# A change to a kernel

A Trainium2 kernel in raw Bass. Each change is traced through the code before it is run; then its result is given, and at the end why.

## The inputs

From the reference program:

~~~python
D_MODEL = 1024
BATCH = 1
SEQ = 512
DEPTH = 1
CHUNK = 64
Q_BLOCK = 128
MEM_TOKENS = 256
D_MIX = D_MODEL
RWKV_HEAD = 64
RWKV_WIDTH = D_MIX // 2
RWKV_HEADS = RWKV_WIDTH // RWKV_HEAD
DECAY_LORA = 64
AAA_LORA = 64
GATE_LORA = 128
RWKV_COLS = 3 * RWKV_WIDTH + DECAY_LORA + AAA_LORA + GATE_LORA
GN_EPS = 64e-5
DIFF_WIDTH = D_MIX - RWKV_WIDTH
DIFF_HEADS = 4
DIFF_VDIM = DIFF_WIDTH // DIFF_HEADS
DIFF_QKDIM = DIFF_VDIM // 2
DIFF_COLS = 3 * DIFF_WIDTH
D_IN_TOTAL = RWKV_COLS + DIFF_COLS
MEM_HEADS = 4
MEM_HEAD_DIM = D_MODEL // MEM_HEADS
D_FF = 4 * D_MODEL
RMS_EPS = 1e-5
NEG_INF = -1e30
DEPTH_2 = 2
HEAD_DIM = 128
EPS = 1e-6
N_HEADS_A = 4
A_WIDTH = N_HEADS_A * HEAD_DIM
IDX_HEADS = 8
IDX_DIM = 64
IDX_TOPK_MAX = 256
N_HEADS_B = 4
GLA_DK = 64
GLA_DV = 128
GLA_GATE_RANK = 16
GLA_TAU = 16.0
B_WIDTH = N_HEADS_B * GLA_DV
N_HEADS_C = 8
C_WIDTH = N_HEADS_C * HEAD_DIM
SB_QBLOCK = 128
ROPE_THETA = 500000.0
ROPE_FRACTION = 4
D_FF_2 = 4 * D_MODEL
def setup_inputs(seed=0):
    out = dict(first_inputs(seed))
    for name, value in second_inputs(seed + 1).items():
        if name != "x":
            out[name + "_2"] = value
    return out
def setup_inputs(seed=0):
    import zlib
    import numpy as np
    out = dict(_drawn_inputs(seed))
    spreads = {}
    factors = {'a0': 2.705,
     'k_k': 2.719,
     'lnx_b': 4.222,
     'norm_mem_w': 6.081,
     'norm_src_w': 4.614,
     'gq_a_2': 8.0,
     'gk_a_2': 8.0,
     'g_gla_2': 6.909,
     'gq_c_2': 8.0,
     'gk_c_2': 8.0}
    for name, (base, spread) in spreads.items():
        noise = np.random.default_rng([zlib.crc32(name.encode()), seed]).standard_normal(out[name].shape)
        drawn = base * np.exp(spread * noise) if base else spread * noise
        out[name] = __import__('jax').numpy.asarray(drawn.astype(out[name].dtype))
    for name, factor in factors.items():
        out[name] = (out[name] * factor).astype(out[name].dtype)
    return out
~~~

## The kernel

This version passes the check below. Parts that the changes do not touch are left out, as marked.

~~~python
from contextlib import ExitStack
import math
import numpy as np
import concourse.bass as bass
from concourse import mybir
F32 = mybir.dt.float32
F32R = mybir.dt.float32r
ACT = mybir.ActivationFunctionType
ALU = mybir.AluOpType
AX = mybir.AxisListType
P = 128
S = 512
KT = 8
TT = S // P
# ... lines 15 to 18 left out
NEG = -1.0e30
# ... lines 20 to 57 left out
def constants():
# ... lines 59 to 68 left out
    def rope(name, head, width):
        rot = width // 4
        half = rot // 2
        inv = np.power(500000.0, -np.arange(half, dtype=np.float32) * 2.0 / rot).astype(np.float32)
        ang = t.astype(np.float32)[None, :] * inv[:, None]
        cos, sin, m = np.ones((P, S)), np.zeros((P, S)), np.zeros((P, P))
        for base in range(0, P, width):
            for j in range(half):
                cos[base + j] = cos[base + half + j] = np.cos(ang[j])
                sin[base + j] = sin[base + half + j] = np.sin(ang[j])
                m[base + half + j, base + j] = -1.0
                m[base + j, base + half + j] = 1.0
        put("cos_" + name, cos)
        put("sin_" + name, sin)
        put("rope_" + name, m)
# ... lines 84 to 107 left out
        self.sems, self.own, self.n, self.latest = sems, own, {}, None
    def inc(self, name=None):
        name = name or self.own
        self.n[name] = self.n.get(name, 0) + 1
        self.latest = (self.sems[name], self.n[name])
        return self.sems[name], 1
def build(nc, x_d, mem_d, w_d, c_d, v_d, out_d, stop=None):
    ctx = ExitStack()
    with ctx:
# ... lines 117 to 125 left out
        HN, (HNR,) = sb_both("HN", [P, KT, S])
# ... lines 127 to 129 left out
        NA = 61
        AR, AR_PARTS = sb_both("AR", [P, NA, S])
        C = sb("C", [P, N_CONST])
        V = sb("V", [P, N_VEC])
        SM = sb("SM", [P, 192])
        PB = [ctx.enter_context(nc.psum_tensor(f"PB{i}", [P, S], F32)) for i in range(8)]
        names = ["w_used", "w_round", "w_split", "x_hi", "x_lo", "hid_sq", "hid_hi", "half_h", "act_step", "dve_step", "pool_step", "stage", "x_in", "mem_in", "c_in", "v_in", "stored",
                 "norm_h", "norm_sq", "norm_acc", "norm_ms", "norm_rs", "norm_out",
                 "ev_act", "ev_dve", "lora_in", "kk_sq", "bonus_in", "prep_mm", "prep_act", "prep_dve",
                 "sig_ready", "a_ready", "kkln_in", "kk_rs", "cs_ready", "exp_ready", "exp_used", "lam_in", "lam_mm", "lam_exp",
                 "sc_mm", "sc_max", "sc_exp", "prob", "tr_mm", "tr_ev", "pv_mm", "o_ev",
                 "on_sq", "on_mm", "on_rs", "on_out",
                 "ch_in", "ch_tr", "ch_trev", "ch_aq", "ch_aqev", "ch_t0", "ch_t0ev", "lv_x", "lv_xev", "lv_y", "lv_yev",
                 "w1_mm", "w1_ev", "kv_mm", "g_ev", "sa_mm", "sa_ev", "gu_mm", "y_mm", "y_ev",
                 "gn_in", "gn_mm", "gn_c", "gn_sq", "gn_rs", "mix_out",
# ... lines 145 to 151 stand in the diff
        def cst(name, a=0, b=None):
            o, n = CO[name]
            return C[:, o + a:o + (n if b is None else b)]
        def vec(name, a=0, b=None):
            o, n = VO[name]
            return V[:, o + a:o + (n if b is None else b)]
        def sc(name):
            return cst("scalars", SC[name], SC[name] + 1)
        flat = AR[:, :, :].rearrange("p a n -> p (a n)")
# ... lines 161 to 181 left out
        PIPE = 3
# ... lines 183 to 186 left out
        def nmax(i, m=0, n=1):
            return SM[:, 48 + 2 * (i % 4) + m:48 + 2 * (i % 4) + m + n]
        def psum_of(i, m=0, n=1):
            return SM[:, 56 + 2 * (i % 4) + m:56 + 2 * (i % 4) + m + n]
        def recip(i, m=0, n=1):
            return SM[:, 64 + 2 * (i % 4) + m:64 + 2 * (i % 4) + m + n]
        def tile(t):
            return slice(t * P, (t + 1) * P)
        def pk(a, n=1, w=None):
            return AR[:, a:a + n, :].rearrange("p a (h n) -> p (a h) n", n=w)
        AQ, BQ = pk(41, 4, 256), pk(45, 4, 256)
# ... lines 198 to 215 left out
        SPLIT_NO = {name: n for n, name in enumerate(SPLITS)}
        def x_full(x, k):
            return MN[:, k, :] if x == "src" else MO[:, k, :] if x == "mo" else HN[:, k, :]
        def x_hi(x, k):
            return MNH[:, k, :] if x == "src" else arr(SPLITS[x][k], SPLITS[x][k] + 1)[:, 0, :]
        def x_lo(x, k):
            return MNL[:, k, :] if x == "src" else arr(24 + k, 25 + k)[:, 0, :] if x == "mo" else HNR[:, k, :]
# ... lines 223 to 238 stand in the diff
        GQS, GCS = SM[:, 121:122], SM[:, 122:123]
# ... lines 240 to 245 stand in the diff
        CQ, CK, CV = AR[:, 0:8, :], AR[:, 8:16, :], AR[:, 16:24, :]
        CL, CN, CPR = (AR[:, a:a + 4, :] for a in (24, 28, 32))
        CR, CPT, CSQ, CRS = (AR[:, a:a + 2, :] for a in (36, 38, 40, 42))
        def PT_of(name):
            return {"diff": PT, "mem": MPT, "A": APT, "C": CPT}[name]
# ... lines 251 to 266 left out
        def _(pool):
            def split_unit(i, j):
# ... lines 269 to 272 left out
                pool.tensor_tensor(WH[:, j % 2, :], w, ones, ALU.mult).then_inc(sems["w_round"], 1)
# ... lines 274 to 276 left out
            ones = cst("ones", 0, 1).to_broadcast([P, KT * P])
# ... lines 278 to 284 left out
        def _(act):
# ... lines 286 to 291 left out
            def f(out, in_, func, **k):
                return act.activation(out, in_, func, **k)
            def rstd(n, eps, w=S):
                act.wait_ge(sems["norm_ms"], n + 1)
                f(LN[:, 0:w], PB[4][:, 0:w], ACT.Ln, scale=1.0 / 1024, bias=sc(eps)).then_inc(*A.inc())
                act.wait_ge(*A.latest)
                f(RS[:, 0:w], LN[:, 0:w], ACT.Exp, scale=-0.5).then_inc(*A.inc("norm_rs"))
# ... lines 299 to 355 left out
            def tr_evac(name, j, n, bank=0):
                b = BASE[name]
                act.wait_ge(sems["tr_mm"], b + j + 1)
                if j >= 2:
                    act.wait_ge(sems["pv_mm"], b + j - 1)
                f(PT_of(name)[:, j % 2, 0:n * P], PB[bank][:, 0:n * P], ACT.Copy).then_inc(*A.inc("tr_ev"))
# ... lines 362 to 464 left out
            def mlp(n, nxt, eps):
                for half in range(2):
                    done = 32 * n + 16 * half
                    up = UNIT[f"up{n}{'ab'[half]}"]
                    def hidden_tile(i, j):
# ... lines 470 to 474 left out
                        act.activation(RL[:, j % 2, :], RL[:, j % 2, :], ACT.Square).then_inc(sems["hid_sq"], 1)
                        act.wait_ge(sems["hid_sq"], i * 4 + (done + j + 1))
                        hi = MAH[:, i * 4 + j, :] if isinstance(i, int) else MAH[:, bass.ds(i * 4 + j, 1), :].rearrange("p a n -> p (a n)")
                        act.activation(hi, RL[:, j % 2, :], ACT.Copy).then_inc(sems["hid_hi"], 1)
# ... lines 479 to 486 left out
                for k in range(KT):
                    act.wait_ge(sems["norm_h"], RES[nxt] + k + 1)
                    f(SQ[:, k, :], H[:, k, :], ACT.Square).then_inc(*A.inc("norm_sq"))
# ... lines 490 to 494 left out
            for k in range(KT):
                act.wait_ge(sems["norm_out"], N_FINAL * KT + k + 1)
                f(SQ[:, k, :], H[:, k, :], ACT.Square).then_inc(*A.inc("norm_sq"))
# ... lines 498 to 500 left out
            def ev2(i, out, scale=1.0, func=ACT.Copy):
                act.wait_ge(sems["w_used"], UNIT["i_q"] + i + 1)
                f(out, PB[i % 2][:, :], func, scale=scale).then_inc(*A.inc("ev_act"))
            def head_rstd(j, bank, out, done, nm, nr):
# ... lines 505 to 507 left out
                f(out, PB[bank][:, :], ACT.Ln, scale=1.0 / P, bias=sc("eps2")).then_inc(*A.inc())
                act.wait_ge(*A.latest)
                f(out, out, ACT.Exp, scale=-0.5).then_inc(*A.inc(nr))
            for i in range(30):
                dst, s_ = ((IQ[:, i, :], 1.0) if i < 4 else (IK, 1.0) if i == 4 else (MISC, 1.0) if i == 5 else
                           (GQ[:, i - 6, :], 0.125) if i < 8 else (GK[:, i - 8, :], 1.0) if i < 10 else
                           (QA[:, i - 10, :], 1.0) if i < 14 else (KA[:, i - 14, :], 1.0) if i < 18 else
                           (VA[:, i - 18, :], 1.0) if i < 22 else (GV[:, i - 22, :], 1.0) if i < 26 else
                           (OG[:, i - 26, :], 1.0))
                if i < 26:
# ... lines 518 to 524 stand in the diff
                    act.wait_ge(*A.latest)
# ... lines 526 to 564 stand in the diff
            steps = STEPS["A"]
            b = BASE["A"]
            for i in range(len(steps) + PIPE):
                if i < len(steps):
                    w = (steps[i][1] + 1) * P
# ... lines 570 to 583 stand in the diff
            act.preload_act_table_set("natural_log")
            for k in range(KT):
                act.wait_ge(sems["norm_h"], RES[N_FFN0] + k + 1)
                f(SQ[:, k, :], H[:, k, :], ACT.Square).then_inc(*A.inc("norm_sq"))
            end_stage()
            rstd(N_FFN0, "eps2")
            round_x("mlp1", N_FFN0)
            mlp(1, N_MIX1, "eps2")
            round_x("c", N_MIX1)
            for i in range(25):
                if i < 24:
                    act.wait_ge(sems["w_used"], UNIT["c_q"] + i + 1)
                    dst = CQ[:, i, :] if i < 8 else CK[:, i - 8, :] if i < 16 else CV[:, i - 16, :]
                    f(dst, PB[i % 4][:, :], ACT.Copy).then_inc(*A.inc("ev_act"))
                    if i < 16:
# ... lines 599 to 601 left out
                        f(CSQ[:, i % 2, :], dst, ACT.Square).then_inc(*A.inc("c_sq"))
# ... lines 603 to 607 left out
            for r in range(pairs + 3):
# ... lines 609 to 614 left out
                for i, w in new:
                    act.wait_ge(*A.latest)
                    f(CL[:, i % 4, 0:w], CL[:, i % 4, 0:w], ACT.Exp, scale=-1.0).then_inc(*A.inc("c_exp"))
                for j in (2 * r - 2, 2 * r - 1):
                    if 0 <= j < len(steps):
# ... lines 620 to 623 left out
                        f(CPR[:, j % 4, 0:w], CN[:, j % 4, 0:w], ACT.Exp).then_inc(*A.inc("c_prob"))
                for i, w in new:
                    act.wait_ge(sems["c_exp"], i + 1)
                    f(CL[:, i % 4, 0:w], CL[:, i % 4, 0:w], ACT.Ln, bias=sc("one")).then_inc(*A.inc("c_l"))
# ... lines 628 to 630 left out
                for j in (2 * r - 6, 2 * r - 5):
                    if j >= 0:
                        h, t = steps[j]
                        act.wait_ge(sems["pv_mm"], b + j + 1)
                        f(HN[:, h, tile(t)], PB[2 + j % 2][:, 0:P], ACT.Copy).then_inc(*A.inc("o_ev"))
# ... lines 636 to 646 left out
        def _(dve):
# ... lines 648 to 653 left out
            def tt(out, a, b, op):
                return dve.tensor_tensor(out, a, b, op)
            def stt(out, a, scalar, b, op0, op1):
                return dve.scalar_tensor_tensor(out, a, scalar, b, op0, op1)
            def ts(out, a, s1, s2, op0, op1=None):
                if op1 is None:
                    return dve.tensor_scalar(out, a, s1, None, op0)
                return dve.tensor_scalar(out, a, s1, s2, op0, op1)
# ... lines 662 to 715 left out
                dve.wait_ge(sems["ev_act"], m + 1)
# ... lines 717 to 805 left out
            for t in range(TT):
# ... lines 807 to 810 left out
                for n in range(8):
                    dve.wait_ge(sems["ch_aq"], 10 * t + n + 1)
                    h = 4 * (n % 4 // 2) + n % 2
                    dst = AQ if n < 4 else BQ
# ... lines 815 to 851 left out
            for p in range(4):
# ... lines 853 to 857 left out
                tt(HN[:, p, :], HN[:, p, :], GT[:, p, :], ALU.mult).then_inc(*D.inc("mix_out"))
# ... lines 859 to 868 left out
            for i in range(len(steps) + 1):
                if i < len(steps):
                    dve.wait_ge(sems["sc_mm"], BASE["mem"] + i + 1)
                    rd(nmax(i), PB[4 + i % 2][:, 0:MEM], ALU.max, negate=True).then_inc(*D.inc("sc_max"))
                if i:
                    j = i - 1
                    dve.wait_ge(sems["sc_exp"], EXPB["mem"] + j + 1)
                    dve.reciprocal(recip(j), psum_of(j)).then_inc(*D.inc())
                    dve.wait_ge(*D.latest)
                    ts(MPR[:, j % 2, 0:MEM], MPR[:, j % 2, 0:MEM], recip(j), None, ALU.mult).then_inc(*D.inc("prob"))
# ... lines 879 to 890 left out
            ts(GQS, vec("gq_a"), P ** -0.5, None, ALU.mult).then_inc(*D.inc())
            ts(GCS, vec("gq_c"), P ** -0.5, None, ALU.mult).then_inc(*D.inc())
            def rope(j):
                kind = "i" if j < 5 else "a"
                x = rope_plane(j)
                dve.wait_ge(sems["rope_mm"], j + 1)
                tt(T1, PB[3][:, :], cst("sin_" + kind), ALU.mult).then_inc(*D.inc())
                tt(x, x, cst("cos_" + kind), ALU.mult).then_inc(*D.inc())
                dve.wait_ge(*D.latest)
                tt(x, x, T1, ALU.add).then_inc(*D.inc("rope_ev"))
            for j in range(5):
                rope(j)
                if j == 4:
                    dve.wait_ge(sems["iw_tr"], 1)
                    ts(IW, PB[2][:, :].rearrange("p (t n) -> p t n", n=P)[:, :, 32:40], 8 ** -0.5, None, ALU.mult, None)\
                        .then_inc(*D.inc("iw_ev"))
            for p in range(2):
                dve.wait_ge(sems["gate_mm"], p + 1)
                ts(GE[0][:, p, :], PB[4 + p][:, :], vec("b_gate", p, p + 1), None, ALU.add).then_inc(*D.inc("gate_in"))
            dve.wait_ge(sems["gate_ln"], 1)
            stt(GB, GE[0], 0.0, GE[1], ALU.min, ALU.subtract).then_inc(*D.inc())
            dve.wait_ge(*D.latest)
            for p in range(2):
# ... lines 914 to 1011 stand in the diff
                else:
                    dve.wait_ge(*D.latest)
                    for p in range(2):
                        e = t * P + P - 1
                        stt(GSH[:, t + 1, p * P:(p + 1) * P], GSH[:, t, p * P:(p + 1) * P], GEB[:, p, e:e + 1], PB[bank][:, o + p * P:o + (p + 1) * P], ALU.mult, ALU.add)\
                            .then_inc(*D.inc("sh_ev" if p else None))
            for h in range(4):
                dve.wait_ge(sems["go_rs"], h + 1)
                stt(HN[:, 4 + h, :], PB[4 + h][:, :], vec("g_gla"), GSQ[:, h, :], ALU.mult, ALU.mult).then_inc(*D.inc("go_ev"))
            dve.wait_ge(*D.latest)
            for h in range(4):
                tt(HN[:, 4 + h, :], HN[:, 4 + h, :], OG[:, h, :], ALU.mult).then_inc(*D.inc("gla_out"))
            steps = STEPS["A"]
            for i in range(len(steps) + 1):
# ... lines 1026 to 1035 stand in the diff
                        tt(pb[:, 0:w], pb[:, 0:w], SCORE[:, t, 0:w], ALU.add).then_inc(*D.inc())
                    dve.wait_ge(*D.latest)
                    rd(nmax(i), pb[:, 0:w], ALU.max, negate=True).then_inc(*D.inc("sc_max"))
                if i:
                    j = i - 1
                    w = (steps[j][1] + 1) * P
                    dve.wait_ge(sems["sc_exp"], EXPB["A"] + j + 1)
                    dve.reciprocal(recip(j), psum_of(j)).then_inc(*D.inc())
                    dve.wait_ge(*D.latest)
                    ts(APR[:, j % 2, 0:w], APR[:, j % 2, 0:w], recip(j), None, ALU.mult).then_inc(*D.inc("prob"))
# ... lines 1046 to 1054 left out
            for j in range(16):
                x = CQ[:, j, :] if j < 8 else CK[:, j - 8, :]
                dve.wait_ge(sems["c_rs"], j + 1)
                stt(x, x, GCS if j < 8 else vec("gk_c"), CRS[:, j % 2, :], ALU.mult, ALU.mult).then_inc(*D.inc("c_sc"))
            steps = STEPS["C"]
            for i in range(len(steps)):
# ... lines 1061 to 1067 left out
                stt(la, z[:, 0:w], 0.0, nl, ALU.max, ALU.add).then_inc(*D.inc("c_nl"))
                dve.wait_ge(*D.latest)
                tt(la[:, w - P:w], la[:, w - P:w], cst("strict"), ALU.mult).then_inc(*D.inc())
                dve.wait_ge(*D.latest)
                dve.tensor_tensor_scan(rc[:, ::-1], cst("ones", 0, 1).to_broadcast([P, w]), la[:, ::-1], 0.0, ALU.mult, ALU.add)\
# ... lines 1073 to 1076 left out
                tt(la[:, w - P:w], la[:, w - P:w], cst("strict_bias"), ALU.add).then_inc(*D.inc("c_la"))
# ... lines 1078 to 1083 left out
            for k in range(KT):
                dve.wait_ge(sems["w_used"], UNIT["down2b"] + 2 * (k + 1))
                tt(H[:, k, :], H[:, k, :], PB[6 + k % 2][:, :], ALU.add).then_inc(*D.inc("norm_h"))
        @block.tensor
        def _(pe):
# ... lines 1089 to 1091 left out
            free = [None] * 8
# ... lines 1093 to 1098 left out
            def take(b):
                if free[b] is not None:
                    pe.wait_ge(sems[free[b][0]], free[b][1])
                    free[b] = None
            def mm(out, lhsT, rhs, start=True, stop=True, **k):
                return pe.matmul(out, lhsT, rhs, start=start, stop=stop, **k)
            def tr(out, in_):
                return pe.transpose(out, in_, cst("ident"))
# ... lines 1107 to 1201 left out
                        pe.wait_ge(sems["ev_act"], 26)
# ... lines 1203 to 1222 left out
                    pe.wait_ge(sems["tr_ev"], j + 1)
# ... lines 1224 to 1345 left out
            project_tok(8, 0, "ev_act", "src", tiles=2, evbase=evb + 8)
            project(8, 0, "ev_act", "mem", evbase=evb + 16)
            steps = STEPS["mem"]
            b0 = BASE["mem"]
            pe.wait_ge(sems["ev_act"], evb + 24)
# ... lines 1351 to 1372 left out
                    pe.wait_ge(sems["tr_ev"], b0 + j + 1)
# ... lines 1374 to 1381 left out
            pe.wait_ge(sems["o_ev"], 16)
# ... lines 1383 to 1436 left out
            def rope_mm(j):
                if j < 5:
                    pe.wait_ge(sems["ev_act"], EV2 + j + 1)
                else:
                    pe.wait_ge(sems["a_sc"], j - 4)
                take(3)
                mm(PB[3][:, :], cst("rope_i" if j < 5 else "rope_a"), rope_plane(j)).then_inc(*T.inc("rope_mm"))
                free[3] = ("rope_ev", j + 1)
            for i in range(30):
# ... lines 1446 to 1450 left out
                if 2 <= i < 7:
                    rope_mm(i - 2)
                if i == 7:
                    pe.wait_ge(sems["ev_act"], EV2 + 6)
                    for t in range(TT):
                        last = tr(PB[2][:, tile(t)], MISC[:, tile(t)])
                        if t == TT - 1:
                            last.then_inc(*T.inc("iw_tr"))
                    free[2] = ("iw_ev", 1)
                    for p in range(2):
# ... lines 1461 to 1468 stand in the diff
                        b = 6 + n % 2
                        r = slice(64 * (h % 2), 64 * (h % 2) + 64)
                        take(b)
                        mm(PB[b][:, 0:(t + 1) * P], IQ[r, h // 2, tile(t)], IK[r, 0:(t + 1) * P]).then_inc(*T.inc("idx_mm"))
                        free[b] = ("idx_r", n + 1)
                if 11 <= i < 19:
                    j = i - 11
                    pe.wait_ge(sems["a_sq"], j + 1)
# ... lines 1477 to 1484 stand in the diff
                        q, th = n // 2, n % 2
                        r = slice(64 * q, 64 * q + 64)
                        take(4 + n)
                        for e in range(4):
                            t, p = 2 * th + e // 2, e % 2
                            k_, q_ = (GK, GQ) if l == 0 else (GKE, GQE)
                            last = mm(PB[4 + n][:, tile(e)], k_[r, p, tile(t)], q_[r, p, tile(t)])
# ... lines 1492 to 1538 stand in the diff
            for i in range(len(steps) + PIPE):
# ... lines 1540 to 1563 stand in the diff
                        if k == t:
                            last.then_inc(*T.inc("pv_mm"))
                    free[b] = ("o_ev", 16 + j + 1)
            pe.wait_ge(sems["o_ev"], 32)
            take(0)
            project(8, 0, "norm_h", "oab", evbase=RES[N_FFN0])
            take(4)
# ... lines 1571 to 1573 left out
            for i in range(24):
# ... lines 1575 to 1579 left out
                if 1 <= i < 17:
                    pe.wait_ge(sems["c_sq"], i)
                    take(4)
                    mm(PB[4][:, :], cst("ones"), CSQ[:, (i - 1) % 2, :]).then_inc(*T.inc("c_nm"))
                    free[4] = ("c_rs", i)
            pe.wait_ge(sems["c_sc"], 16)
            pe.wait_ge(sems["ev_act"], EV3 + 24)
            steps = STEPS["C"]
            b0 = BASE["C"]
            for r in range(len(steps) // 2 + 3):
                for i in (2 * r, 2 * r + 1):
                    if i < len(steps):
# ... lines 1592 to 1595 left out
                        mm(PB[b][:, 0:w], CQ[:, h, tile(t)], CK[:, h, 0:w]).then_inc(*T.inc("sc_mm"))
                        free[b] = ("c_la", i + 1)
                for j in (2 * r - 6, 2 * r - 5):
                    if j >= 0:
                        h, t = steps[j]
                        pe.wait_ge(sems["tr_ev"], b0 + j + 1)
# ... lines 1602 to 1617 left out
            pe.wait_ge(sems["o_ev"], 64)
# ... lines 1619 to 1704 left out
~~~

## The check

Each version is built for the chip and then run in the instruction-level simulator with its race detector on. The run must end, and the outputs must be finite and agree with the reference within bounds. A version can fail by a data race, a semaphore race, a deadlock, NaN or inf, wrong values, a read of memory that it has not written, or a refusal by the build. The simulator fills memory that was never written with NaN and refuses most reads of bytes that still belong to an earlier tile.

## Change 1, to the kernel above

~~~diff
--- before.py
+++ after.py
@@ -145,7 +145,7 @@
                  "relu", "mlp_a",
                  "rope_mm", "rope_ev", "iw_tr", "iw_ev", "gate_mm", "gate_in", "gate_ln", "gb_ready", "idx_mm", "idx_r", "idx_acc",
                  "a_sq", "a_mm", "a_rs", "a_sc", "lv_d", "lv_e", "lv_in", "lvl_mm", "lvl_ev", "att",
-                 "g_eb", "g_ed", "gla_out", "g_ede", "ke_in", "ke_tr", "ke_ev", "kv2_mm", "sh_ev", "go_mm", "go_sq", "go_nm", "go_rs", "go_ev",
+                 "g_eb", "g_ed", "gla_out", "g_ede", "ke_in", "ke_tr", "ke_ev", "kv2_mm", "sh_ev", "go_mm", "go_sq", "go_nm", "go_ln", "go_rs", "go_ev",
                  "c_sq", "c_nm", "c_rs", "c_sc", "c_exp", "c_l", "c_nl", "c_la", "c_prob"]
         sems = {n: ctx.enter_context(nc.semaphore(n)) for n in names}
         slot_loaded = [ctx.enter_context(nc.semaphore(f"slot_loaded{i}")) for i in range(RING)]
@@ -223,16 +223,16 @@
         IQ, IK, MISC = AR[:, 0:4, :], AR[:, 4, :], AR[:, 47, :]
         QA, KA, VA = AR[:, 6:10, :], AR[:, 10:14, :], AR[:, 14:18, :]
         GQ, GK, GV, OG = AR[:, 18:20, :], AR[:, 20:22, :], AR[:, 22:26, :], AR[:, 26:30, :]
-        SCORE, WORK, RLU, T1 = AR[:, 30:34, :], AR[:, 41, :], AR[:, 35:37, :], AR[:, 37, :]
+        SCORE, RLU, T1 = AR[:, 30:34, :], AR[:, 35:37, :], AR[:, 37, :]
+        WORK, EQ = AR[:, 35, :], AR[:, 36, :]
         SQA, RA, GB = AR[:, 38:40, :], AR[:, 40:42, :], AR[:, 42:44, :]
         GE = [AR[:, 44:46, :], AR[:, 46:48, :]]
-        GQE, GKE, ATT, LV = AR[:, 48:50, :], AR[:, 50:52, :], AR[:, 52:56, :], AR[:, 35:37, :]
+        GQE, GKE, ATT = AR[:, 48:50, :], AR[:, 50:52, :], AR[:, 52:56, :]
         GEB, GED = AR[:, 0:2, :], AR[:, 2:4, :]
         GKT = AR[:, 56:58, :].rearrange("p a (t n) -> p (a t) n", n=256)
         GSH = AR[:, 58:60, :].rearrange("p a (t n) -> p (a t) n", n=256)
         GSQ = AR[:, 44:48, :]
         APR, APT = AR[:, 35:37, :], AR[:, 38:40, :]
-        EQ, PRE = AR[:, 37, :], AR[:, 40, :]
         IW = SM[:, 80:112].rearrange("p (t h) -> p t h", h=8)
         TOP = SM[:, 112:120]
         NGT = SM[:, 120:121]
@@ -240,6 +240,7 @@
         EV2 = 50
         EV3 = EV2 + 30
         LEVELS = [None, 1, 2, 4, 8, 16, 32, 64]
+        LEVEL_AT = {11 + 2 * l: l for l in range(8)}
         INDEX_STEPS = [(t, h) for t in range(1, TT) for h in range(8)]
         def rope_plane(j):
             return IQ[:, j, :] if j < 4 else IK if j == 4 else QA[:, j - 5, :] if j < 9 else KA[:, j - 9, :]
@@ -518,7 +519,7 @@
                     ev2(i, dst, s_)
                 else:
                     ev2(i, dst, 1.0, ACT.Silu)
-                if i == 9:
+                if i == 7:
                     for p in range(2):
                         act.wait_ge(sems["gate_in"], p + 1)
                         f(GE[1][:, p, :], GE[0][:, p, :], ACT.Abs).then_inc(*A.inc())
@@ -526,39 +527,43 @@
                     f(GE[1], GE[1], ACT.Exp, scale=-1.0).then_inc(*A.inc())
                     act.wait_ge(*A.latest)
                     f(GE[1], GE[1], ACT.Ln, bias=sc("one")).then_inc(*A.inc("gate_ln"))
-                if 10 <= i < 18:
-                    j = i - 10
-                    if j >= 2:
-                        act.wait_ge(sems["a_mm"], j - 1)
-                    act.wait_ge(*A.latest)
-                    f(SQA[:, j % 2, :], dst, ACT.Square).then_inc(*A.inc("a_sq"))
-                    for n in range(3 * j, 3 * j + 3):
+                if 7 <= i < 11:
+                    for n in range(6 * (i - 7), 6 * (i - 7) + 6):
                         w = (INDEX_STEPS[n][0] + 1) * P
                         act.wait_ge(sems["idx_mm"], n + 1)
                         if n >= 2:
                             act.wait_ge(sems["idx_acc"], n - 1)
                         f(RLU[:, n % 2, 0:w], PB[6 + n % 2][:, 0:w], ACT.Relu, scale=0.125).then_inc(*A.inc("idx_r"))
+                if 10 <= i < 18:
+                    j = i - 10
+                    if j >= 2:
+                        act.wait_ge(sems["a_mm"], j - 1)
+                    act.wait_ge(sems["ev_act"], EV2 + i + 1)
+                    f(SQA[:, j % 2, :], dst, ACT.Square).then_inc(*A.inc("a_sq"))
                 if 11 <= i < 19:
                     head_rstd(i - 11, 2, RA[:, (i - 11) % 2, :], "a_sc", "a_mm", "a_rs")
-                if 18 <= i < 25:
-                    l = i - 17
+                if i in LEVEL_AT and LEVEL_AT[i] < 7:
+                    l = LEVEL_AT[i] + 1
                     act.wait_ge(sems["lv_d"], l)
                     f(GE[l % 2], GE[l % 2], ACT.Abs).then_inc(*A.inc())
                     act.wait_ge(*A.latest)
                     f(GE[l % 2], GE[l % 2], ACT.Exp, scale=-1.0 / 16).then_inc(*A.inc("lv_e"))
-            f(GEB, GB, ACT.Exp, scale=1.0 / 16).then_inc(*A.inc("g_eb"))
-            act.wait_ge(sems["g_ed"], 1)
-            f(GED, GED, ACT.Exp, scale=1.0 / 16).then_inc(*A.inc("g_ede"))
-            for n in range(2):
-                act.wait_ge(sems["ke_tr"], n + 1)
-                f(GKT[:, 2 * n:2 * n + 2, :], PB[n][:, :].rearrange("p (t n) -> p t n", n=256), ACT.Copy)\
-                    .then_inc(*A.inc("ke_ev"))
-            for h in range(4):
-                act.wait_ge(sems["go_mm"], h + 1)
-                f(GSQ[:, h, :], PB[4 + h][:, :], ACT.Square).then_inc(*A.inc("go_sq"))
+                if i == 12:
+                    act.wait_ge(sems["g_ed"], 1)
+                    f(GEB, GB, ACT.Exp, scale=1.0 / 16).then_inc(*A.inc("g_eb"))
+                    f(GED, GED, ACT.Exp, scale=1.0 / 16).then_inc(*A.inc("g_ede"))
+                if i == 26:
+                    for n in range(2):
+                        act.wait_ge(sems["ke_tr"], n + 1)
+                        f(GKT[:, 2 * n:2 * n + 2, :], PB[4 + n][:, :].rearrange("p (t n) -> p t n", n=256), ACT.Copy)\
+                            .then_inc(*A.inc("ke_ev"))
+                if i == 28:
+                    for h in range(4):
+                        act.wait_ge(sems["go_mm"], h + 1)
+                        f(GSQ[:, h, :], PB[4 + h][:, :], ACT.Square).then_inc(*A.inc("go_sq"))
             for h in range(4):
                 act.wait_ge(sems["go_nm"], h + 1)
-                f(GSQ[:, h, :], PB[h][:, :], ACT.Ln, scale=1.0 / P, bias=sc("eps2")).then_inc(*A.inc())
+                f(GSQ[:, h, :], PB[2 + h % 2][:, :], ACT.Ln, scale=1.0 / P, bias=sc("eps2")).then_inc(*A.inc("go_ln"))
             act.wait_ge(*A.latest)
             for h in range(4):
                 f(GSQ[:, h, :], GSQ[:, h, :], ACT.Exp, scale=-0.5).then_inc(*A.inc("go_rs"))
@@ -570,14 +575,14 @@
                     act.wait_ge(sems["sc_max"], b + i + 1)
                     if i >= 2:
                         act.wait_ge(sems["tr_mm"], b + i - 1)
-                    f(APR[:, i % 2, 0:w], PB[4 + i % 2][:, 0:w], ACT.Exp, bias=nmax(i), accum_out=psum_of(i))\
+                    f(APR[:, i % 2, 0:w], PB[i % 2][:, 0:w], ACT.Exp, bias=nmax(i), accum_out=psum_of(i))\
                         .then_inc(*A.inc("sc_exp"))
                 if 2 <= i < len(steps) + 2:
-                    tr_evac("A", i - 2, steps[i - 2][1] + 1)
+                    tr_evac("A", i - 2, steps[i - 2][1] + 1, 2)
                 if i >= PIPE:
                     h, t = steps[i - PIPE]
                     act.wait_ge(sems["pv_mm"], b + i - PIPE + 1)
-                    f(HN[:, h, tile(t)], PB[2 + (i - PIPE) % 2][:, 0:P], ACT.Copy).then_inc(*A.inc("o_ev"))
+                    f(HN[:, h, tile(t)], PB[3 + (i - PIPE) % 2][:, 0:P], ACT.Copy).then_inc(*A.inc("o_ev"))
             act.wait_ge(*A.latest)
             act.wait_ge(sems["gla_out"], 4)
             round_x("oab")
@@ -914,98 +919,97 @@
                 dve.tensor_tensor_scan(GE[0][:, p, :], cst("reset128"), GB[:, p, :], 0.0, ALU.mult, ALU.add).then_inc(*D.inc())
             dve.wait_ge(*D.latest)
             dve.tensor_copy(GB, GE[0]).then_inc(*D.inc("gb_ready"))
-            def a_scale(j):
-                x = rope_plane(5 + j)
-                dve.wait_ge(sems["a_rs"], j + 1)
-                stt(x, x, GQS if j < 4 else vec("gk_a"), RA[:, j % 2, :], ALU.mult, ALU.mult).then_inc(*D.inc("a_sc"))
-            for j in range(9):
-                if j < 8:
-                    for n in range(3 * j, 3 * j + 3):
-                        t, h = INDEX_STEPS[n]
-                        w = (t + 1) * P
-                        dve.wait_ge(sems["idx_r"], n + 1)
-                        if h == 0:
-                            ts(SCORE[:, t, 0:w], RLU[:, n % 2, 0:w], IW[:, t, h:h + 1], None, ALU.mult, None)\
-                                .then_inc(*D.inc("idx_acc"))
-                        else:
-                            dve.wait_ge(*D.latest)
-                            stt(SCORE[:, t, 0:w], RLU[:, n % 2, 0:w], IW[:, t, h:h + 1], SCORE[:, t, 0:w], ALU.mult, ALU.add)\
-                                .then_inc(*D.inc("idx_acc"))
-                if j:
-                    a_scale(j - 1)
-            dve.wait_ge(*D.latest)
-            for t in range(1, TT):
-                w = (t + 1) * P
-                tt(SCORE[:, t, w - 64:w], SCORE[:, t, w - 64:w], cst("chunk_bias"), ALU.add).then_inc(*D.inc())
-            def topk(t):
-                w = (t + 1) * P
-                s = SCORE[:, t, 0:w]
-                for n in range(16):
-                    src = s if n == 0 else WORK[:, 0:w]
-                    dve.max(TOP, src).then_inc(*D.inc())
-                    dve.wait_ge(*D.latest)
-                    if n < 15:
-                        dve.match_replace(WORK[:, 0:w], TOP, src, -3.0e38).then_inc(*D.inc())
-                        dve.wait_ge(*D.latest)
-                thr = TOP[:, 7:8]
-                ts(EQ[:, 0:w], s, thr, None, ALU.is_equal).then_inc(*D.inc())
-                ts(s, s, thr, None, ALU.is_gt).then_inc(*D.inc())
-                dve.wait_ge(*D.latest)
-                dve.tensor_reduce(NGT, s, AX.X, ALU.add).then_inc(*D.inc())
-                dve.tensor_tensor_scan(PRE[:, 0:w], cst("ones", 0, 1).to_broadcast([P, w]), EQ[:, 0:w], 0.0, ALU.mult, ALU.add)\
-                    .then_inc(*D.inc())
-                dve.wait_ge(*D.latest)
-                ts(NGT, NGT, -1.0, 128.0, ALU.mult, ALU.add).then_inc(*D.inc())
-                dve.wait_ge(*D.latest)
-                stt(EQ[:, 0:w], PRE[:, 0:w], NGT, EQ[:, 0:w], ALU.is_le, ALU.mult).then_inc(*D.inc())
-                dve.wait_ge(*D.latest)
-                tt(s, s, EQ[:, 0:w], ALU.add).then_inc(*D.inc())
-                dve.wait_ge(*D.latest)
-                ts(s, s, -1.0, -NEG, ALU.add, ALU.mult).then_inc(*D.inc())
-                dve.wait_ge(*D.latest)
             def rel(l, dst):
                 s = LEVELS[l]
                 g = GB.rearrange("p a (g n) -> p (a g) n", n=2 * s)
                 tt(dst.rearrange("p a (g n) -> p (a g) n", n=2 * s), g, g[:, :, s - 1:s].to_broadcast([P, 1024 // (2 * s), 2 * s]),
                    ALU.subtract).then_inc(*D.inc("lv_d"))
+            dve.wait_ge(*D.latest)
             rel(1, GE[1])
-            for l in range(8):
-                mask = cst("gla_mask", 7 * P, 8 * P) if l == 0 else cst("gla_mask", (l - 1) * P, l * P)
-                mask = mask.unsqueeze(1).to_broadcast([P, 4, P])
-                if 1 <= l < 7:
-                    dve.wait_ge(sems["lv_in"], 2 * l)
-                    rel(l + 1, GE[(l + 1) % 2])
-                for n in range(4):
-                    dve.wait_ge(sems["lvl_mm"], 4 * l + n + 1)
-                    if n >= 2:
-                        dve.wait_ge(*D.latest)
-                    dst = (ATT[:, n, :] if l == 0 else LV[:, n % 2, :]).rearrange("p (a n) -> p a n", n=P)
-                    tt(dst, PB[4 + n][:, :].rearrange("p (a n) -> p a n", n=P), mask, ALU.mult).then_inc(*D.inc("lvl_ev"))
-                    if l and n:
-                        dve.wait_ge(sems["lvl_ev"], 4 * l + n)
-                        tt(ATT[:, n - 1, :], ATT[:, n - 1, :], LV[:, (n - 1) % 2, :], ALU.add).then_inc(*D.inc("att"))
-                if l:
-                    dve.wait_ge(sems["lvl_ev"], 4 * l + 4)
-                    tt(ATT[:, 3, :], ATT[:, 3, :], LV[:, 1, :], ALU.add).then_inc(*D.inc("att"))
-                if l < 7:
-                    dve.wait_ge(sems["lv_e"], l + 1)
-                    tt(GQE, GQ, GE[(l + 1) % 2], ALU.mult).then_inc(*D.inc("lv_in"))
-                    tt(GKE, GK, GE[(l + 1) % 2], ALU.mult).then_inc(*D.inc("lv_in"))
-                if 1 <= l:
-                    rope(4 + l)
+            rel(2, GE[0])
+            for n, (t, h) in enumerate(INDEX_STEPS):
+                w = (t + 1) * P
+                dve.wait_ge(sems["idx_r"], n + 1)
+                if h == 0:
+                    ts(SCORE[:, t, 0:w], RLU[:, n % 2, 0:w], IW[:, t, h:h + 1], None, ALU.mult, None).then_inc(*D.inc("idx_acc"))
+                else:
+                    dve.wait_ge(*D.latest)
+                    stt(SCORE[:, t, 0:w], RLU[:, n % 2, 0:w], IW[:, t, h:h + 1], SCORE[:, t, 0:w], ALU.mult, ALU.add)\
+                        .then_inc(*D.inc("idx_acc"))
+            dve.wait_ge(*D.latest)
+            for t in range(1, TT):
+                w = (t + 1) * P
+                tt(SCORE[:, t, w - 64:w], SCORE[:, t, w - 64:w], cst("chunk_bias"), ALU.add).then_inc(*D.inc())
             dve.wait_ge(sems["idx_mm"], 24)
             b3 = GB.rearrange("p a (t n) -> p (a t) n", n=P)
             tt(GED.rearrange("p a (t n) -> p (a t) n", n=P), b3[:, :, P - 1:P].to_broadcast([P, 8, P]), b3, ALU.subtract)\
                 .then_inc(*D.inc("g_ed"))
-            rope(12)
-            dve.wait_ge(sems["lvl_mm"], 32)
-            dve.wait_ge(sems["g_ede"], 1)
-            tt(GKE, GK, GED, ALU.mult).then_inc(*D.inc("ke_in"))
-            tt(GQE, GQ, GEB, ALU.mult).then_inc(*D.inc("ke_in"))
-            topk(1)
+            def a_scale(j):
+                x = rope_plane(5 + j)
+                dve.wait_ge(sems["a_rs"], j + 1)
+                stt(x, x, GQS if j < 4 else vec("gk_a"), RA[:, j % 2, :], ALU.mult, ALU.mult).then_inc(*D.inc("a_sc"))
+            def topk_round(t, n):
+                w = (t + 1) * P
+                src = SCORE[:, t, 0:w] if n == 0 else WORK[:, 0:w]
+                dve.wait_ge(*D.latest)
+                dve.max(TOP, src).then_inc(*D.inc())
+                dve.wait_ge(*D.latest)
+                if n < 15:
+                    dve.match_replace(WORK[:, 0:w], TOP, src, -3.0e38).then_inc(*D.inc())
+                else:
+                    topk_end(t)
+            def topk_end(t):
+                w = (t + 1) * P
+                s = SCORE[:, t, 0:w]
+                thr = TOP[:, 7:8]
+                ts(EQ[:, 0:w], s, thr, None, ALU.is_equal).then_inc(*D.inc())
+                ts(s, s, thr, None, ALU.is_gt).then_inc(*D.inc())
+                dve.wait_ge(*D.latest)
+                dve.tensor_reduce(NGT, s, AX.X, ALU.add).then_inc(*D.inc())
+                dve.tensor_tensor_scan(WORK[:, 0:w], cst("ones", 0, 1).to_broadcast([P, w]), EQ[:, 0:w], 0.0, ALU.mult, ALU.add)\
+                    .then_inc(*D.inc())
+                dve.wait_ge(*D.latest)
+                ts(NGT, NGT, -1.0, 128.0, ALU.mult, ALU.add).then_inc(*D.inc())
+                dve.wait_ge(*D.latest)
+                stt(EQ[:, 0:w], WORK[:, 0:w], NGT, EQ[:, 0:w], ALU.is_le, ALU.mult).then_inc(*D.inc())
+                dve.wait_ge(*D.latest)
+                tt(s, s, EQ[:, 0:w], ALU.add).then_inc(*D.inc())
+                dve.wait_ge(*D.latest)
+                ts(s, s, -1.0, -NEG, ALU.add, ALU.mult).then_inc(*D.inc())
+            rounds = [(t, n) for t in range(1, TT) for n in range(16)]
+            for i in range(11, 27):
+                if i in LEVEL_AT:
+                    l = LEVEL_AT[i]
+                    mask = cst("gla_mask", 7 * P, 8 * P) if l == 0 else cst("gla_mask", (l - 1) * P, l * P)
+                    for n in range(4):
+                        dve.wait_ge(sems["lvl_mm"], 4 * l + n + 1)
+                        dst, src = (x.rearrange("p (a n) -> p a n", n=P) for x in (ATT[:, n, :], PB[4 + n][:, :]))
+                        if l == 0:
+                            tt(dst, src, mask.unsqueeze(1).to_broadcast([P, 4, P]), ALU.mult).then_inc(*D.inc("lvl_ev"))
+                        else:
+                            dve.copy_predicated(dst, mask.bitcast(mybir.dt.uint32).unsqueeze(1).to_broadcast([P, 4, P]), src)\
+                                .then_inc(*D.inc("lvl_ev"))
+                    if l < 7:
+                        dve.wait_ge(sems["lv_e"], l + 1)
+                        tt(GQE, GQ, GE[(l + 1) % 2], ALU.mult).then_inc(*D.inc("lv_in"))
+                        tt(GKE, GK, GE[(l + 1) % 2], ALU.mult).then_inc(*D.inc("lv_in"))
+                    else:
+                        dve.wait_ge(sems["g_ede"], 1)
+                        tt(GKE, GK, GED, ALU.mult).then_inc(*D.inc("ke_in"))
+                        tt(GQE, GQ, GEB, ALU.mult).then_inc(*D.inc("ke_in"))
+                    if l + 3 <= 8:
+                        dve.wait_ge(sems["lv_in"], 2 * l + 2)
+                        if l + 2 > 2:
+                            rel(l + 2, GE[l % 2])
+                if i < 19:
+                    a_scale(i - 11)
+                if 12 <= i < 20:
+                    rope(5 + i - 12)
+                for t, n in rounds[3 * (i - 11):3 * (i - 11) + 3]:
+                    topk_round(t, n)
             for t in range(3):
                 dve.wait_ge(sems["kv2_mm"], max(t + 1, 2))
-                bank, o = (2, 256 * t) if t < 2 else (3, 0)
+                bank, o = (6, 256 * t) if t < 2 else (7, 0)
                 dve.wait_ge(sems["g_eb"], 1)
                 if t == 0:
                     dve.tensor_copy(GSH[:, 1, :], PB[bank][:, o:o + 256]).then_inc(*D.inc("sh_ev"))
@@ -1026,10 +1030,8 @@
                 if i < len(steps):
                     h, t = steps[i]
                     w = (t + 1) * P
-                    if h == 0 and t >= 2:
-                        topk(t)
                     dve.wait_ge(sems["sc_mm"], BASE["A"] + i + 1)
-                    pb = PB[4 + i % 2]
+                    pb = PB[i % 2]
                     if t == 0:
                         tt(pb[:, 64:P], pb[:, 64:P], cst("chunk_bias"), ALU.add).then_inc(*D.inc())
                     else:
@@ -1461,8 +1463,8 @@
                         take(4 + p)
                         mm(PB[4 + p][:, :], vec("gate_up", p * P, (p + 1) * P)[0:16], MISC[0:16, :]).then_inc(*T.inc("gate_mm"))
                         free[4 + p] = ("gate_in", p + 1)
-                if 10 <= i < 18:
-                    for n in range(3 * (i - 10), 3 * (i - 10) + 3):
+                if 7 <= i < 11:
+                    for n in range(6 * (i - 7), 6 * (i - 7) + 6):
                         t, h = INDEX_STEPS[n]
                         if n == 0:
                             pe.wait_ge(sems["rope_ev"], 5)
@@ -1477,8 +1479,8 @@
                     take(2)
                     mm(PB[2][:, :], cst("ones"), SQA[:, j % 2, :]).then_inc(*T.inc("a_mm"))
                     free[2] = ("a_rs", j + 1)
-                if 18 <= i < 26:
-                    l = i - 18
+                if i in LEVEL_AT:
+                    l = LEVEL_AT[i]
                     if l:
                         pe.wait_ge(sems["lv_in"], 2 * l)
                     for n in range(4):
@@ -1492,47 +1494,50 @@
                             if e == 3:
                                 last.then_inc(*T.inc("lvl_mm"))
                         free[4 + n] = ("lvl_ev", 4 * l + n + 1)
-                if 19 <= i < 27:
-                    rope_mm(5 + i - 19)
-            pe.wait_ge(sems["ke_in"], 2)
-            for n in range(2):
-                take(n)
-                for e in range(4):
-                    t, p = 2 * n + e // 2, e % 2
-                    last = tr(PB[n][:, tile(e)], GKE[:, p, tile(t)])
-                    if e == 3:
-                        last.then_inc(*T.inc("ke_tr"))
-                free[n] = ("ke_ev", n + 1)
-            pe.wait_ge(sems["ev_act"], EV2 + 30)
-            for t in range(3):
-                if t == 0 or t == 2:
-                    take(2 + t // 2)
-                pe.wait_ge(sems["ke_ev"], t // 2 + 1)
-                for h in range(4):
-                    r = slice(64 * (h % 2), 64 * (h % 2) + 64)
-                    o = (256 * t if t < 2 else 0) + P * (h // 2)
-                    last = mm(PB[2 + t // 2][r, o:o + P], GKT[:, t, h * 64:h * 64 + 64], GV[:, h, tile(t)])
-                    if h == 3:
-                        last.then_inc(*T.inc("kv2_mm"))
-            pe.wait_ge(sems["att"], 28)
-            for h in range(4):
-                take(4 + h)
-                for t in range(TT):
-                    th, e = t // 2, 2 * (t % 2) + h // 2
-                    mm(PB[4 + h][:, tile(t)], GV[:, h, tile(t)], ATT[:, 2 * (h % 2) + th, tile(e)], start=t == 0, stop=t == 0, skip_group_check=True)
-            pe.wait_ge(sems["sh_ev"], 3)
-            for h in range(4):
-                r = slice(64 * (h % 2), 64 * (h % 2) + 64)
-                for t in range(1, TT):
-                    last = mm(PB[4 + h][:, tile(t)], GSH[r, t, P * (h // 2):P * (h // 2) + P], GQE[r, h // 2, tile(t)], start=False, stop=True, skip_group_check=True)
-                    if t == 3:
-                        last.then_inc(*T.inc("go_mm"))
-                free[4 + h] = ("go_ev", h + 1)
+                if 12 <= i < 20:
+                    rope_mm(5 + i - 12)
+                if i == 26:
+                    pe.wait_ge(sems["ke_in"], 2)
+                    for n in range(2):
+                        take(4 + n)
+                        for e in range(4):
+                            t, p = 2 * n + e // 2, e % 2
+                            last = tr(PB[4 + n][:, tile(e)], GKE[:, p, tile(t)])
+                            if e == 3:
+                                last.then_inc(*T.inc("ke_tr"))
+                        free[4 + n] = ("ke_ev", n + 1)
+                if i == 27:
+                    pe.wait_ge(sems["ev_act"], EV2 + 26)
+                    for t in range(3):
+                        if t == 0 or t == 2:
+                            take(6 + t // 2)
+                        pe.wait_ge(sems["ke_ev"], t // 2 + 1)
+                        for h in range(4):
+                            r = slice(64 * (h % 2), 64 * (h % 2) + 64)
+                            o = (256 * t if t < 2 else 0) + P * (h // 2)
+                            last = mm(PB[6 + t // 2][r, o:o + P], GKT[:, t, h * 64:h * 64 + 64], GV[:, h, tile(t)])
+                            if h == 3:
+                                last.then_inc(*T.inc("kv2_mm"))
+                    free[6] = free[7] = ("sh_ev", 3)
+                if i == 28:
+                    for h in range(4):
+                        take(4 + h)
+                        for t in range(TT):
+                            th, e = t // 2, 2 * (t % 2) + h // 2
+                            mm(PB[4 + h][:, tile(t)], GV[:, h, tile(t)], ATT[:, 2 * (h % 2) + th, tile(e)], start=t == 0, stop=t == 0, skip_group_check=True)
+                    pe.wait_ge(sems["sh_ev"], 3)
+                    for h in range(4):
+                        r = slice(64 * (h % 2), 64 * (h % 2) + 64)
+                        for t in range(1, TT):
+                            last = mm(PB[4 + h][:, tile(t)], GSH[r, t, P * (h // 2):P * (h // 2) + P], GQE[r, h // 2, tile(t)], start=False, stop=True, skip_group_check=True)
+                            if t == 3:
+                                last.then_inc(*T.inc("go_mm"))
+                        free[4 + h] = ("go_ev", h + 1)
             for h in range(4):
                 pe.wait_ge(sems["go_sq"], h + 1)
-                take(h)
-                mm(PB[h][:, :], cst("ones"), GSQ[:, h, :]).then_inc(*T.inc("go_nm"))
-                free[h] = ("go_rs", h + 1)
+                take(2 + h % 2)
+                mm(PB[2 + h % 2][:, :], cst("ones"), GSQ[:, h, :]).then_inc(*T.inc("go_nm"))
+                free[2 + h % 2] = ("go_ln", h + 1)
             pe.wait_ge(sems["rope_ev"], 13)
             steps = STEPS["A"]
             b0 = BASE["A"]
@@ -1540,24 +1545,24 @@
                 if i < len(steps):
                     h, t = steps[i]
                     w = (t + 1) * P
-                    b = 4 + i % 2
+                    b = i % 2
                     take(b)
                     mm(PB[b][:, 0:w], QA[:, h, tile(t)], KA[:, h, 0:w]).then_inc(*T.inc("sc_mm"))
                     free[b] = ("sc_exp", EXPB["A"] + i + 1)
                 if 2 <= i < len(steps) + 2:
                     j = i - 2
                     pe.wait_ge(sems["prob"], b0 + j + 1)
-                    take(0)
+                    take(2)
                     for k in range(steps[j][1] + 1):
-                        last = tr(PB[0][:, tile(k)], APR[:, j % 2, tile(k)])
+                        last = tr(PB[2][:, tile(k)], APR[:, j % 2, tile(k)])
                         if k == steps[j][1]:
                             last.then_inc(*T.inc("tr_mm"))
-                    free[0] = ("tr_ev", b0 + j + 1)
+                    free[2] = ("tr_ev", b0 + j + 1)
                 j = i - PIPE
                 if j >= 0:
                     h, t = steps[j]
                     pe.wait_ge(sems["tr_ev"], b0 + j + 1)
-                    b = 2 + j % 2
+                    b = 3 + j % 2
                     take(b)
                     for k in range(t + 1):
                         last = mm(PB[b][:, 0:P], VA[:, h, tile(k)], APT[:, j % 2, tile(k)], start=k == 0, stop=k == t)
~~~

### Trace

1. The hunks, in order.
- Semaphore `go_ln` is added.
- Names: WORK becomes plane AR 35 and EQ plane 36 (both inside RLU 35:37). LV and PRE go.
- `LEVEL_AT` maps i=11,13,...,25 to levels 0..7.
- ACT: the gate block moves from i==9 to 7. Index relus run six per trip at i=7..10, and Abs/Exp levels at i=11..23. GEB and GED are formed at 12, the GKT copies (AR 56:58) run at 26 from PB[4..5], and GSQ at 28. Ln reads PB[2..3].
- ACT in attention A: scores in PB[0..1], transposes in PB[2], pv in PB[3..4].
- DVE: all index sums first, then trips i=11..26 with a level, `a_scale`, `rope` and three top-k rounds. `copy_predicated` merges levels into ATT. GSH (AR 58:60) is read from PB[6..7].
- PE: the same moves. ke transposes at i==26, kv2 at 27, go matmuls at 28, all inside the 30-trip projection loop; the `att` and `EV2 + 30` waits go.

2. Does the gate at i==7 lock up? PE at i=7 transposes MISC, then issues gate matmuls and index matmuls 0..5. DVE does rope(0..4), `iw_ev`, `gate_in`; ACT then makes `gate_ln`. DVE goes on to GB, rel(1), rel(2) and index n=0. Matmul n=2 takes bank 6 on `idx_r` 1, which ACT gives after `gate_ln`. Relu n=2 waits `idx_acc` 1. Nothing waits on a later trip. ACT overwrites plane 47 (MISC) only after `gate_in` 2, which follows `gate_mm` 2. Closed.

3. Trips 11..13. At 11, PE waits `a_sq` 1 (ACT, i=10), does a_mm 0, then level 0 on banks 4..7, free at `gate_in` and `idx_r` 23, 24. ACT does head_rstd(0) and Abs/Exp of GE[1] on `lv_d` 1. DVE reads level 0, waits `lv_e` 1, writes GQE and GKE, and scales plane 5. At 12, rope_mm(5) waits `a_sc` 1, given in DVE trip 11. At 13, level 1 waits `lv_in` 2, and rope_mm(6) takes bank 3 on `rope_ev` 6 from DVE trip 12. Closed.

4. GE turnover: at l=1, rel(3) writes GE[1], whose level-1 value was last read by the products at l=0; `dve.wait_ge(sems["lv_in"], 2 * l + 2)` stands before it. rel runs to level 7 at l=5, so `lv_d` reaches 7, the last value ACT waits for. Closed.

5. Top-k: 16 trips times 3 is 48 rounds, 3 rows of 16. Every round begins with `dve.wait_ge(*D.latest)`. WORK and EQ replace RLU only after all 24 index sums. The scan may overwrite WORK at n=15 because `max` has been waited for. Attention reuses 35:37 as APR after `sc_max`, later on DVE. Closed.

6. `copy_predicated` takes a mask of the same width read as uint32, PSUM data and an SBUF destination: one PSUM tensor input, as the Trainium skill's PSUM page allows. Level masks for s=1..64 and the diagonal would be disjoint; the mask contents are left out. ATT is complete for the go matmuls because taking banks 4..7 at 26 and 27 waits `lvl_ev` 29..32, so the dropped `att` wait is covered.

7. GEB and GED overwrite IQ planes 0..3. ACT waits `g_ed` 1, which DVE issues after `idx_mm` 24, the last IQ read. Closed.

8. Tail banks. kv2 uses 6 and 7, freed at `sh_ev` 3, and three increments are made. The go matmuls take 4, 5 on `ke_ev` and 6, 7 on `sh_ev`. `go_nm` uses 2, 3 with `go_ln` h+1; at h=2 it waits `go_ln` 1, which ACT gives. Attention takes 3 on `go_ln` 4 and 4 on `go_ev` 1. Afterwards `o_ev` 32 covers 0..4. OG (planes 26..29) is finished on ACT before `go_rs`. Closed.

9. Next, two SBUF targets moved inside the projection loop: GKT and GSH. What do projections 27, 28 and 29 still read? The operand is read through `x_hi`, `arr(SPLITS[x][k], SPLITS[x][k] + 1)` for any x other than "src", that is, eight AR planes, one per k. The SPLITS table is left out, so the planes must be bounded by what the passing code leaves untouched until projection 29.

10. Planes written during the passing loop: IQ 0..3, IK 4, QA/KA/VA 6..17, GQ/GK/GV 18..25, OG 26..28 before projection 29 ends, SCORE 31..33 (t from 1), RLU 35..36, T1 37, SQA 38..39, RA 40..41, GB 42..43, GE 44..47, GQE/GKE 48..51, ATT 52..55. With `NA = 61`, that leaves 5, 30 (SCORE row 0, never written), 34, 56, 57, 58, 59, 60, and at most 29, which is written only after the last projection. That is eight planes, nine with 29, for an operand that needs eight. So at least three of 56..59 hold x_hi, whichever selection the table makes. The passing code wrote 56..59 only after the loop: the `ke_tr` transposes came after trip 29, and `ke_ev` after that.

11. Does the new order hold GKT back? PE at i=26: projection 26, then `if i == 26:` transposes with `ke_tr`. ACT at i=26: `act.wait_ge(sems["ke_tr"], n + 1)`, then the copy into GKT, planes 56 and 57. PE goes straight on to projection 27, reading x_hi planes, and waits `ke_ev` only in the i==27 block after it. Nothing orders ACT's write with PE's projection 27 reads. At least one of 56, 57 is x_hi: dropping one plane of the nine leaves one at least.

12. GSH has the same fault: DVE writes 58 and 59 after `kv2_mm`, issued in trip 27, and projections 28 and 29 follow. In trip 28 PE waits `sh_ev` 3 after projection 28, so projection 28 runs unordered against those writes, and projection 29 would read overwritten planes on any schedule. The values of OG would also be wrong.

13. Could the operand be "src" (MNH)? MN serves the memory source, per `project_tok(... "src" ...)`. The mixing input of the second layer goes through HN, whose lo part is HNR, so x_hi comes from AR. This is an inference from unprinted lines, and the plane count supports it closely.

14. Weighing: waits, banks and top-k close. The fault is GKT (then GSH) written over the x_hi planes while PE still projects trips 27..29. The race detector would meet the unordered ACT write and PE read before any comparison of outputs. The forecast is a data race.

Verdict before the run: it fails with a data race (chance of passing: 13 in 100).

### Result

The version failed with a data race.

~~~text
RaceCondition: Single-core race (core 0)
WRITE(AR) without proper synchronization with prior op READ(AR_r48_53) which is PE instruction #6290, but this WRITE is only synchronized with PE instructions through #6278.
Prior Instruction I-12262 :  PE Matmult out=[dt.float32@PB1_set:[[512, 128], [1, 512]]] in=[dt.float32r@AR_r48_53_set+4096:[[6656, 128], [1, 512]], dt.float32r@WL_set+1408:[[2048, 128], [1, 128]]] start_tensor_calc=False stop_tensor_calc=False tile_size=(128, 128) tile_position=(0, 0) 
Current Instruction I-1424 : ACT Activation wait:S[ke_tr]>=1 out=[dt.float32@AR_set+28672:[[31232, 128], [1, 512]]] in=[dt.float32@PB4_set:[[512, 128], [1, 512]], 0, 1, 0] func=ActivationFunctionType.Copy  update:S[ke_ev]++1
~~~

## Trying a fix

Step 11 found it: `AR_set+28672` is plane 56 (28672/512), `GKT` written on ACT, while projection 27 on PE (`PB1`) reads it as x_hi (48 + 4096/512). Step 12 adds `GSH`. Both need planes idle by trip 26: 38..41, last used by `SQA` and `RA`.

~~~diff
--- before.py
+++ after.py
@@ -230,6 +230,6 @@
         GQE, GKE, ATT = AR[:, 48:50, :], AR[:, 50:52, :], AR[:, 52:56, :]
         GEB, GED = AR[:, 0:2, :], AR[:, 2:4, :]
-        GKT = AR[:, 56:58, :].rearrange("p a (t n) -> p (a t) n", n=256)
-        GSH = AR[:, 58:60, :].rearrange("p a (t n) -> p (a t) n", n=256)
+        GKT = AR[:, 38:40, :].rearrange("p a (t n) -> p (a t) n", n=256)
+        GSH = AR[:, 40:42, :].rearrange("p a (t n) -> p (a t) n", n=256)
         GSQ = AR[:, 44:48, :]
         APR, APT = AR[:, 35:37, :], AR[:, 38:40, :]
~~~

`ke_tr` follows all eight `a_mm` reads of `SQA`, and DVE has consumed `RA` through `a_rs` 8 before it writes `GSH`. `APT` reuses 38..39 only after `tr_mm`, behind the kv2 reads; `GSH` ends before stage C uses 40..41. No x_hi plane is written in the loop. The remaining risk is a hidden second fault, such as a mask value other than one under `copy_predicated`, or an unprinted use of 38..41; both look less likely than a pass. Chance of passing: 84 in 100.

The patched version passed the check.

The run confirms that 38..41 serve for `GKT` and `GSH`; the patched version was not run on a chip. The patch cures the fault, adds no wait and keeps the changed order of work. By the printed lines `GB`, planes 42..43, is also idle by trip 26 and could hold either; no run tried it. No run tested the `GSH` line alone, so its need rests on step 12. Reading the view as starting at plane 48, and the planes as x_hi, rests on left-out lines.

## Why change 1 failed

The rule comes from the code and the message: a semaphore orders a write only after what precedes its increment. Before the change, PE's wait for `ke_in` and the transposes stood after trip 29, so `ke_tr` implied that every projection was done.

The values on a chip would be wrong too (not run): PE waits `ke_ev` 2 in the i == 27 block, so projections 28 and 29 read an overwritten plane 56 on every schedule.

The trace in hindsight. The forecast was right. Steps 9 to 11 decided it: eight free planes, nine with 29, for an eight-plane operand, so 56 or 57 must be `x_hi`; then projection 27 against the `GKT` copy. Steps 9, 10 and 13 inferred the operand's planes because SPLITS is left out; the message bears out that the operand lies in AR. Step 12's second fault, `GSH` on 58:60 while projections 28 and 29 still read, was not reached by the failing run; the patched version does not have it, since `GSH` moves to 40:42. The waits closed in steps 2 to 8 stand unchanged in the patched version, which passed. Step 3 misnames one plane: DVE trip 11 scales `rope_plane(5)`, which is AR plane 6, not plane 5; nothing in the forecast turns on it.

To carry over. When work that used to follow a loop is moved inside it, list the buffers that work writes and check whether the loop's remaining trips still read or write those planes, under the same name or another, such as a split operand sharing the arena.
